# A change to a kernel

A Trainium2 kernel in Tile. Each change is traced through the code before it is run; then its result is given, and at the end why.

## The inputs

From the reference program:

~~~python
D_MODEL = 1024
BATCH = 1
SEQ = 256
DEPTH = 1
N_HEADS = 8
HEAD_DIM = D_MODEL // N_HEADS
ATTN_WIDTH = N_HEADS * HEAD_DIM
CONV_WIDTH = D_MODEL
CONV_KERNEL = 31
MOBA_BLOCK = 256
MOBA_TOPK = 3
Q_CHUNK = 64
D_FF = -(-8 * D_MODEL // (3 * 256)) * 256
EPS = 1e-6
IN_SPLITS = (CONV_WIDTH, CONV_WIDTH, ATTN_WIDTH, ATTN_WIDTH, ATTN_WIDTH, D_MODEL, D_MODEL)
IN_WIDTH = sum(IN_SPLITS)
kernel_name = 'hybrid_conformer_conv_moba_swiglu'
_first_inputs = setup_inputs
_narrow_inputs = setup_inputs
_drawn_inputs = setup_inputs
def setup_inputs(seed: int = 0) -> dict:
    key = jax.random.key(seed)
    ks = jax.random.split(key, 20)
    f32 = jnp.float32
    def nrm(k, shape, fan_in):
        return jax.random.normal(k, shape, f32) * (fan_in ** -0.5)
    def gain(k, shape):
        return 1.0 + 0.01 * jax.random.normal(k, shape, f32)
    def bias(k, shape):
        return 0.01 * jax.random.normal(k, shape, f32)
    return {
        'x': jax.random.normal(ks[0], (BATCH, SEQ, D_MODEL), f32),
        'norm1_g': gain(ks[1], (DEPTH, D_MODEL)),
        'w_in': nrm(ks[2], (DEPTH, D_MODEL, IN_WIDTH), D_MODEL),
        'dw_w': nrm(ks[3], (DEPTH, CONV_KERNEL, CONV_WIDTH), CONV_KERNEL),
        'dw_b': bias(ks[4], (DEPTH, CONV_WIDTH)),
        'conv_ln_g': gain(ks[5], (DEPTH, CONV_WIDTH)),
        'conv_ln_b': bias(ks[6], (DEPTH, CONV_WIDTH)),
        'w_conv_out': nrm(ks[7], (DEPTH, CONV_WIDTH, D_MODEL), CONV_WIDTH),
        'q_norm_g': gain(ks[8], (DEPTH, HEAD_DIM)),
        'k_norm_g': gain(ks[9], (DEPTH, HEAD_DIM)),
        'w_attn_out': nrm(ks[10], (DEPTH, ATTN_WIDTH, D_MODEL), ATTN_WIDTH),
        'w_out': nrm(ks[11], (DEPTH, D_MODEL, D_MODEL), D_MODEL),
        'norm2_g': gain(ks[12], (DEPTH, D_MODEL)),
        'w_ffn_gate': nrm(ks[13], (DEPTH, D_MODEL, D_FF), D_MODEL),
        'w_ffn_up': nrm(ks[14], (DEPTH, D_MODEL, D_FF), D_MODEL),
        'w_ffn_down': nrm(ks[15], (DEPTH, D_FF, D_MODEL), D_FF),
    }
def setup_inputs(seed=0):
    import zlib
    import numpy as np
    out = dict(_first_inputs(seed))
    spreads = {}
    factors = {'norm1_g': 8.0,
     'dw_b': 7.615,
     'conv_ln_g': 8.0,
     'conv_ln_b': 8.0,
     'q_norm_g': 8.0,
     'k_norm_g': 8.0,
     'norm2_g': 8.0}
    for name, (base, spread) in spreads.items():
        noise = np.random.default_rng([zlib.crc32(name.encode()), seed]).standard_normal(out[name].shape)
        drawn = base * np.exp(spread * noise) if base else spread * noise
        out[name] = __import__('jax').numpy.asarray(drawn.astype(out[name].dtype))
    for name, factor in factors.items():
        out[name] = (out[name] * factor).astype(out[name].dtype)
    return out
def setup_inputs(seed=0):
    out = dict(_narrow_inputs(seed))
    wider = {'dw_b': 4.81, 'conv_ln_g': 7.59, 'conv_ln_b': 7.52, 'norm2_g': 4.64}
    for name, times in wider.items():
        mean = out[name].mean()
        out[name] = (mean + times * (out[name] - mean)).astype(out[name].dtype)
    return out
def setup_inputs(seed=0):
    import zlib
    import numpy as np
    out = dict(_drawn_inputs(seed))
    spreads = {}
    factors = {}
    for name, (base, spread) in spreads.items():
        noise = np.random.default_rng([zlib.crc32(name.encode()), seed]).standard_normal(out[name].shape)
        drawn = base * np.exp(spread * noise) if base else spread * noise
        out[name] = __import__('jax').numpy.asarray(drawn.astype(out[name].dtype))
    for name, factor in factors.items():
        out[name] = (out[name] * factor).astype(out[name].dtype)
    return out
~~~

## The kernel

This version passes the check below.

~~~python
from collections import defaultdict
from contextlib import ExitStack
import concourse.bass as bass
import concourse.tile as tile
from concourse import mybir
from concourse.masks import make_identity
from concourse._compat import with_exitstack
F32 = mybir.dt.float32
F32R = mybir.dt.float32r
BF16 = mybir.dt.bfloat16
AF = mybir.ActivationFunctionType
ALU = mybir.AluOpType
PSUM = bass.MemoryType.PSUM
P = 128
D = 1024
S = 256
T = S // P
H = 8
KC = 31
FF = 2816
KD = D // P
KF = FF // P
CW = 512
G = 2
EPS = 1e-6
BIG = 1e30
N_DW = KD * KC
C_DB, C_LG, C_LB, C_G2 = (KD * i for i in range(4))
C_QG = 4 * KD
C_KG = C_QG + 1
C_DW = C_KG + 1
N_PAR = C_DW + N_DW
RAW_BUFS = 5
POOL_FROM, POOL_TO = 12, 60
POOL_EVERY = 2
SPL_BUFS = 8
AHEAD = 6
HEAD_STEP = (0, 3, 6, 9)
SLOT = 2.6
LOW_PART = 1.14
TAP = 0.4
TAP_ALONE = 0.53
LAG = 1.0
REFILL = 2
LEAD = 12
WARM = 10
XG = 16
TABLE_SLOT = 57
class Chunk:
    def __init__(self, name, w, lhs, nk, done):
        self.name, self.w, self.lhs, self.nk, self.done = name, w, lhs, nk, done
        self.acc = None
@with_exitstack
def hybrid_block(ctx: ExitStack, tc: tile.TileContext, x, xT, par, w_in, w_co, w_ao, w_o, w_gu, w_dn, out):
    nc = tc.nc
    cst = ctx.enter_context(tc.tile_pool(name="cst", bufs=1))
    wp = ctx.enter_context(tc.tile_pool(name="wp", bufs=1))
    t8 = ctx.enter_context(tc.tile_pool(name="t8", bufs=2))
    sm = ctx.enter_context(tc.tile_pool(name="sm", bufs=2))
    ps = ctx.enter_context(tc.tile_pool(name="ps", bufs=1, space=PSUM))
    early = ctx.enter_context(ExitStack())
    ea = early.enter_context(tc.tile_pool(name="ea", bufs=1))
    ctx.enter_context(tc.manual_schedule())
    def bank(name, *shape):
        return ps.tile([P, *shape], F32, tag="tr", bufs=2, name=name)
    slots = []
    pre, jobs, post, late = (defaultdict(list) for _ in range(4))
    busy = defaultdict(int)
    pe_side, dve_side = defaultdict(float), defaultdict(float)
    def add(*chunks):
        n = chunks[0].nk // G
        parts = [range(n)] if len(chunks) == 1 else [range(n // 2), range(n // 2, n)]
        for part in parts:
            for c in chunks:
                slots.extend((c, g) for g in part)
    raw, hi, lo = {}, {}, {}
    at = {"dma": 0, "split": 0}
    def parts(i):
        return [slice(j, j + 1) for j in range(G)] if i < 3 else [slice(0, G)]
    def stream_dma(upto):
        while at["dma"] < min(upto, len(slots)):
            i = at["dma"]
            c, g = slots[i]
            raw[i] = wp.tile([P, G, CW], F32, tag="raw", bufs=RAW_BUFS, name=f"raw{i}")
            for part in parts(i):
                if i == 0:
                    load_x(part.start, part.stop)
                (nc.sync if i or part.start else nc.scalar).dma_start(raw[i][:, part, :], c.w[g][:, part, :])
                between(i, part)
            at["dma"] += 1
    def on_pool(i):
        return POOL_FROM <= i < POOL_TO and i % POOL_EVERY == POOL_EVERY - 1
    def stream_split(upto):
        while at["split"] < min(upto, len(slots)):
            i = at["split"]
            hi[i] = wp.tile([P, G, CW], F32R, tag="whi", bufs=SPL_BUFS, name=f"whi{i}")
            lo[i] = wp.tile([P, G, CW], F32R, tag="wlo", bufs=SPL_BUFS, name=f"wlo{i}")
            r = raw.pop(i)
            eng = nc.gpsimd if on_pool(i) else nc.vector
            for part in parts(i):
                if i == 0:
                    split_x(part.start)
                nc.scalar.copy(hi[i][:, part, :], r[:, part, :])
                eng.tensor_sub(lo[i][:, part, :], r[:, part, :], hi[i][:, part, :].bitcast(F32))
            at["split"] += 1
    def pair(name):
        return (
            t8.tile([P, KD, S], F32R, tag="t8h", name=name + "h"),
            t8.tile([P, KD, S], F32R, tag="t8l", name=name + "l"),
        )
    def mm3(c, i, g, t, acc=None, cols=slice(0, CW), first=0, last=None):
        xh, xl = c.lhs()
        acc = c.acc[t] if acc is None else acc
        last = c.nk - 1 if last is None else last
        tok = slice(t * P, (t + 1) * P)
        for j in range(G):
            k = g * G + j
            nc.tensor.matmul(acc, xh[:, k, tok], hi[i][:, j, cols], start=(k == first), stop=False)
            nc.tensor.matmul(acc, xl[:, k, tok], hi[i][:, j, cols], start=False, stop=False)
            nc.tensor.matmul(acc, xh[:, k, tok], lo[i][:, j, cols], start=False, stop=(k == last))
    prm = cst.tile([P, N_PAR], F32, name="prm")
    xt = ea.tile([P, XG + KD * S], F32, tag="vs", name="xt")
    xs = cst.tile([P, T, D], F32, name="xs")
    warm = cst.tile([P, P], BF16, name="warm")
    nc.vector.memset(warm, 0.0)
    tiny = cst.tile([P, 1], F32, name="tiny")
    def load_table(func):
        nc.scalar.activation(tiny, warm[:, :1], func)
    wps = bank("wps", 4, P)
    for _ in range(WARM):
        nc.tensor.matmul(wps, warm, warm[:, None, :].to_broadcast([P, 4, P]), start=True, stop=True)
    ident = cst.tile([P, P], F32, name="ident")
    make_identity(nc, ident)
    ones = cst.tile([P, 1], F32, name="ones")
    nc.gpsimd.memset(ones, 1.0)
    mhalf = cst.tile([P, 8], F32, name="mhalf")
    nc.gpsimd.memset(mhalf, -0.5)
    mone = cst.tile([P, T], F32, name="mone")
    nc.gpsimd.memset(mone, -1.0)
    dist = cst.tile([P, 3, P], F32, name="dist")
    for b, base in ((0, 0), (1, -P), (2, 0)):
        nc.gpsimd.iota(dist[:, b, :], pattern=[[1, P]], base=base, channel_multiplier=-1,
                       allow_small_or_imprecise_dtypes=True)
    for b in (0, 2):
        nc.gpsimd.affine_select(out=dist[:, b, :], in_=dist[:, b, :], compare_op=ALU.is_ge, fill=-BIG,
                                base=0, pattern=[[-1, P]], channel_multiplier=1)
    def rsqrt_mean(o, ss, n, width):
        nc.gpsimd.tensor_scalar(o, ss, 1.0 / n, EPS, op0=ALU.mult, op1=ALU.add)
        nc.gpsimd.tensor_tensor(o, o, mhalf[:, :width], op=ALU.pow)
    xg, aoT, yT, mT, hT = {}, {}, {}, {}, {}
    rstd = cst.tile([P, T], F32, name="rstd")
    rhalf = cst.tile([P, T], F32, name="rhalf")
    rstd2 = cst.tile([P, T], F32, name="rstd2")
    gqs = cst.tile([P, 1], F32, name="gqs")
    def r1(t):
        return rstd[:, t : t + 1]
    cacc, ca = {}, {}
    yt = {}
    bst = sm.tile([P, T, 4, 6], F32, bufs=1, name="bst")
    mv = sm.tile([P, T, 2], F32, bufs=1, name="mv")
    lr = sm.tile([P, T], F32, bufs=1, name="lr")
    chains = [{"j": None, "k": 0, "next": b} for b in range(2)]
    load = {"pe": 0.0, "dve": 0.0, "turn": 0}
    def clear(ch):
        j = ch["next"]
        cv = ch["cv"] = ps.tile([P, KC - 1 + S], F32, tag=f"cv{j % 2}", bufs=1, name=f"cv{j}")
        nc.vector.memset(cv[:, : KC - 1], 0.0)
    def refill(ch):
        j, cv = ch["next"], ch["cv"]
        for t in range(T):
            nc.tensor.transpose(cv[:, KC - 1 + t * P : KC - 1 + (t + 1) * P],
                                ca[j // 2][:, t, (j % 2) * P : (j % 2 + 1) * P], ident)
        cacc[j] = ea.tile([P, S], F32, tag="cacc", bufs=4, name=f"cacc{j}")
        ch["j"], ch["k"], ch["next"] = j, 0, j + 2
    def conv_tap(ch):
        j, k = ch["j"], ch["k"]
        w = prm[:, C_DW + j * KC + k : C_DW + j * KC + k + 1]
        src = ch["cv"][:, k : k + S]
        if k == 0:
            nc.vector.tensor_scalar(cacc[j], src, w, prm[:, C_DB + j : C_DB + j + 1], op0=ALU.mult, op1=ALU.add)
        else:
            nc.vector.scalar_tensor_tensor(cacc[j], src, w, cacc[j], op0=ALU.mult, op1=ALU.add)
        ch["k"] += 1
    def run_taps(slot, until):
        while load["dve"] + TAP <= until:
            live = [ch for ch in chains if ch["j"] is not None]
            if not live:
                return
            load["turn"] += 1
            ch = live[load["turn"] % len(live)]
            if len(live) > 1 and load["turn"] % 3 == 0:
                a, b = chains
                lead = (a["j"] - b["j"] + 1) // 2 * KC + a["k"] - b["k"]
                aim = 0 if a["j"] == KD - 2 else LEAD
                ch = a if lead < aim else b if lead > aim else ch
            conv_tap(ch)
            load["dve"] += TAP if len(live) > 1 else TAP_ALONE
            if ch["k"] == KC:
                j, ch["j"] = ch["j"], None
                want_refill(slot, ch)
                if j % 2:
                    last = j == KD - 1
                    at_ = slot + 3
                    if not last and not busy[slot + REFILL]:
                        at_ = slot + REFILL
                    while not last and busy[at_] > 1:
                        at_ += 1
                    (post if at_ == slot + REFILL else jobs)[at_].append(lambda p=j // 2: norm_stats(p))
                    busy[at_] += at_ != slot + REFILL
                    pe_side[at_] += 0.45
                    dve_side[at_] += 0.7
                    if last:
                        for i in range(4):
                            jobs[at_ + 2 + i // 2].append(lambda i=i: norm_back(2 * i))
    def want_refill(slot, ch):
        j = ch["next"]
        if j < KD and j // 2 in ca:
            clear(ch)
            slot += REFILL
            (jobs if busy[slot] else post)[slot].append(lambda: refill(ch))
            pe_side[slot] += 0.25
            dve_side[slot] += 0.1
    def conv_done(p):
        def done(slot, acc):
            first = slot + (2 if p == 0 else 1)
            def gate():
                a = ea.tile([P, T, 256], F32, tag="ca", bufs=4, name=f"ca{p}")
                for t in range(T):
                    sg = sm.tile([P, 256], F32, tag="e0", name=f"csg{p}{t}")
                    nc.scalar.activation(sg, acc[t][:, :256], AF.Sigmoid, scale=r1(t))
                    nc.vector.scalar_tensor_tensor(a[:, t, :], acc[t][:, 256:], r1(t), sg, op0=ALU.mult, op1=ALU.mult)
                ca[p] = a
                for ch in chains:
                    if ch["j"] is None and ch["next"] // 2 == p:
                        clear(ch)
                        (jobs[first + 2] if p == 0 else post[first]).append(lambda ch=ch: refill(ch))
            pre[first].append(gate)
            dve_side[first] += 0.8
        return done
    def norm_stats(p):
        if not yt:
            yt[0] = ea.tile([P, T, D], F32, tag="yt", name="yt")
        tr = bank(f"ytr{p}", T, 256)
        for t in range(T):
            for j in range(2):
                nc.tensor.transpose(tr[:, t, j * P : (j + 1) * P], cacc[2 * p + j][:, t * P : (t + 1) * P], ident)
        nc.scalar.copy(yt[0][:, :, p * 256 : (p + 1) * 256], tr)
        for t in range(T):
            nc.vector.bn_stats(bst[:, t, p, :], tr[:, t, :])
        if p == KD // 2 - 1:
            norm_scale()
    def norm_scale():
        for t in range(T):
            nc.vector.bn_aggr(mv[:, t, :], bst[:, t])
        rsqrt_mean(lr, mv[:, :, 1], 1, T)
        for t in range(T):
            nc.vector.tensor_scalar(yt[0][:, t, :], yt[0][:, t, :], mv[:, t, 0:1], lr[:, t : t + 1],
                                    op0=ALU.subtract, op1=ALU.mult)
    def norm_back(k2):
        if not yT:
            yT[0] = pair("y")
        yh, yl = yT[0]
        tr = bank(f"yb{k2}", 2, S)
        sl = sm.tile([P, 2, S], F32, tag="u", name=f"sl{k2}")
        for j in range(2):
            for t in range(T):
                nc.tensor.transpose(tr[:, j, t * P : (t + 1) * P],
                                    yt[0][:, t, (k2 + j) * P : (k2 + j + 1) * P], ident)
        for j in range(2):
            k = k2 + j
            nc.scalar.activation(sl[:, j, :], tr[:, j, :], AF.Silu, bias=prm[:, C_LB + k : C_LB + k + 1],
                                 scale=prm[:, C_LG + k : C_LG + k + 1])
        nc.scalar.copy(yh[:, k2 : k2 + 2, :], sl)
        nc.vector.tensor_sub(yl[:, k2 : k2 + 2, :], sl, yh[:, k2 : k2 + 2, :].bitcast(F32))
    vs = {}
    qk = {}
    def normed(name, b):
        def done(slot, acc):
            st = {}
            def squares(t):
                if t == 0:
                    st["sq"] = sm.tile([P, T, 4], F32, tag="sq", name="sq")
                sq = st["sq"]
                for h in range(4):
                    junk = sm.tile([P, P], F32, tag="junk", name="junk")
                    nc.scalar.activation(junk, acc[t][:, h * P : (h + 1) * P], AF.Square, scale=r1(t),
                                         accum_out=sq[:, t, h : h + 1])
            def root():
                m = st["m"] = sm.tile([P, T, 4], F32, tag="m", name="m")
                rsqrt_mean(m.rearrange("p t h -> p (t h)"), st["sq"].rearrange("p t h -> p (t h)"), P, 8)
                for t in range(T):
                    nc.gpsimd.tensor_scalar_mul(m[:, t, :], m[:, t, :], r1(t))
            def scale(t):
                if t == 0:
                    qk[name, b] = ea.tile([P, T, CW], F32, tag=name, name=f"{name}{b}")
                o = qk[name, b]
                eng = nc.gpsimd if name == "k" else nc.vector
                heads = lambda a: a.rearrange("p (h e) -> p h e", e=P)
                nc.vector.tensor_tensor(heads(o[:, t, :]), heads(acc[t]), st["m"][:, t, :, None].to_broadcast([P, 4, P]),
                                  op=ALU.mult)
            late[slot + 1].append(lambda: squares(0))
            late[slot + 2].append(lambda: squares(1))
            late[slot + 2].append(root)
            late[slot + 3].append(lambda: scale(0))
            pre[slot + 4].append(lambda: scale(1))
        return done
    def v_done(b):
        def done(slot, acc):
            def evac(t):
                if not vs:
                    vs[0] = ea.tile([P, T, D], F32, tag="vs", name="vs")
                nc.scalar.activation(vs[0][:, t, b * CW : (b + 1) * CW], acc[t], AF.Copy, scale=r1(t))
            late[slot + 1].append(lambda: evac(0))
            late[slot + 2].append(lambda: evac(1))
            at_ = [slot + 2 + i for i in HEAD_STEP]
            for i in range(4):
                head(at_[i - 1] if i else slot + 1, at_[i], at_[i + 1] + 4 if i < 3 else at_[i] + 5, 4 * b + i)
        return done
    def head(first, slot, end, h):
        hs = slice((h % 4) * P, (h % 4 + 1) * P)
        vh = slice(h * P, (h + 1) * P)
        halves = ((0, slice(0, 1)), (1, slice(1, 3)))
        s = {}
        def turn():
            tq = bank(f"tq{h}", 4, P)
            for i, n in enumerate("qk"):
                for t in range(T):
                    nc.tensor.transpose(tq[:, 2 * i + t, :], qk[n, h // 4][:, t, hs], ident)
            s["q"] = sm.tile([P, S], F32, tag="qT", bufs=4, name=f"qT{h}")
            s["k"] = sm.tile([P, S], F32, tag="kT", bufs=4, name=f"kT{h}")
            nc.scalar.activation(s["q"], tq[:, 0:2, :], AF.Copy, scale=gqs)
            nc.scalar.activation(s["k"], tq[:, 2:4, :], AF.Copy, scale=prm[:, C_KG : C_KG + 1])
        def score():
            s["bias"] = sm.tile([P, 3, P], F32, tag="bias", name=f"bias{h}")
            nc.gpsimd.tensor_scalar_mul(s["bias"], dist, 2.0 ** (-8.0 * (h + 1) / H))
            s["sc"] = bank(f"sc{h}", 4, P)
            nc.tensor.matmul(s["sc"][:, 1:3, :], s["q"][:, P:], s["k"], start=True, stop=True)
            nc.tensor.matmul(s["sc"][:, 0, :], s["q"][:, :P], s["k"][:, :P], start=True, stop=True)
            most()
        def most():
            s["nmx"] = sm.tile([P, T], F32, tag="nmx", name=f"nmx{h}")
            for t, b in halves:
                nc.vector.tensor_tensor_reduce(s["bias"][:, b, :], s["sc"][:, b, :], s["bias"][:, b, :], scale=-1.0,
                                               scalar=3.0e38, op0=ALU.add, op1=ALU.min,
                                               accum_out=s["nmx"][:, t : t + 1])
        def expo():
            p = s["p"] = sm.tile([P, 3, P], F32, tag="p", name=f"p{h}")
            den = s["den"] = sm.tile([P, T], F32, tag="den", name=f"den{h}")
            for t, b in halves:
                nc.scalar.activation(p[:, b, :], s["bias"][:, b, :], AF.Exp, bias=s["nmx"][:, t : t + 1], scale=-1.0,
                                     accum_out=den[:, t : t + 1])
            nc.gpsimd.tensor_tensor(den, den, mone, op=ALU.pow)
        def divide():
            for t, b in halves:
                nc.scalar.activation(s["p"][:, b, :], s["p"][:, b, :], AF.Copy, scale=s["den"][:, t : t + 1])
        def turn_p():
            tp = bank(f"tp{h}", 4, P)
            for i in range(3):
                nc.tensor.transpose(tp[:, i, :], s["p"][:, i, :], ident)
            s["pT"] = sm.tile([P, 3, P], F32, tag="pT", name=f"pT{h}")
            nc.scalar.copy(s["pT"], tp[:, 0:3, :])
        def values():
            if not aoT:
                aoT[0] = pair("ao")
            pv = bank(f"pv{h}", S)
            nc.tensor.matmul(pv, vs[0][:, 0, vh], s["pT"][:, 0:2, :], start=True, stop=False)
            nc.tensor.matmul(pv[:, P:], vs[0][:, 1, vh], s["pT"][:, 2, :], start=False, stop=True)
            nc.scalar.copy(aoT[0][0][:, h, :], pv)
            nc.vector.tensor_sub(aoT[0][1][:, h, :], pv, aoT[0][0][:, h, :].bitcast(F32))
        for i in (first, slot, slot + 4, end):
            busy[i] += 1
        pe_side[first] += 0.45
        pe_side[slot] += 0.65
        pe_side[slot + 4] += 0.35
        pe_side[end] += 0.65
        dve_side[slot] += 0.7
        dve_side[end] += 0.35
        jobs[slot].insert(0, score)
        jobs[first].append(turn)
        pre[slot + 2].append(expo)
        pre[slot + 3].append(divide)
        jobs[slot + 4].append(turn_p)
        jobs[end].append(values)
    sgs = ea.tile([P, 2, T, D], F32, tag="sgs", name="sgs")
    mg = sgs[:, 1]
    def gate_done(i, b):
        def done(slot, acc):
            def evac():
                for t in range(T):
                    nc.scalar.activation(sgs[:, i, t, b * CW : (b + 1) * CW], acc[t], AF.Tanh,
                                         scale=rhalf[:, t : t + 1])
            pre[slot + 1].append(evac)
        return done
    def attn_done(b):
        cols = slice(b * CW, (b + 1) * CW)
        def done(slot, acc):
            def evac():
                for t in range(T):
                    nc.vector.scalar_tensor_tensor(mg[:, t, cols], mg[:, t, cols], 1.0, acc[t],
                                                   op0=ALU.add, op1=ALU.mult)
            late[slot + 1].append(evac)
        return done
    def merge_done(b):
        cols = slice(b * CW, (b + 1) * CW)
        def done(slot, acc):
            def evac():
                for t in range(T):
                    u = sm.tile([P, CW], F32, tag="u", name=f"u{b}{t}")
                    nc.vector.scalar_tensor_tensor(u, sgs[:, 0, t, cols], 1.0, acc[t], op0=ALU.add, op1=ALU.mult)
                    nc.vector.tensor_add(mg[:, t, cols], mg[:, t, cols], u)
            def turn():
                if not mT:
                    mT[0] = pair("m")
                mh, ml = mT[0]
                for k2 in (4 * b, 4 * b + 2):
                    tr = bank(f"mtr{k2}", 2, S)
                    for j in range(2):
                        for t in range(T):
                            nc.tensor.transpose(tr[:, j, t * P : (t + 1) * P],
                                                mg[:, t, (k2 + j) * P : (k2 + j + 1) * P], ident)
                    nc.scalar.activation(mh[:, k2 : k2 + 2, :], tr, AF.Copy, scale=0.5)
                    nc.vector.scalar_tensor_tensor(ml[:, k2 : k2 + 2, :], tr, 0.5, mh[:, k2 : k2 + 2, :].bitcast(F32),
                                                   op0=ALU.mult, op1=ALU.subtract)
            pre[slot + 1].append(evac)
            jobs[slot + 2].append(turn)
        return done
    s2 = sm.tile([P, 128], F32, bufs=1, name="s2")[:, : 2 * T].rearrange("p (t b) -> p t b", b=2)
    def out_done(b):
        cols = slice(b * CW, (b + 1) * CW)
        def done(slot, acc):
            def evac():
                for t in range(T):
                    nc.vector.tensor_add(xs[:, t, cols], xs[:, t, cols], acc[t])
            def turn():
                if not hT:
                    hT[0] = pair("h")
                hh, hl = hT[0]
                for k2 in (4 * b, 4 * b + 2):
                    tr = bank(f"htr{k2}", 2, S)
                    for j in range(2):
                        for t in range(T):
                            nc.tensor.transpose(tr[:, j, t * P : (t + 1) * P],
                                                xs[:, t, (k2 + j) * P : (k2 + j + 1) * P], ident)
                    for j in range(2):
                        k = k2 + j
                        g = prm[:, C_G2 + k : C_G2 + k + 1]
                        nc.scalar.activation(hh[:, k, :], tr[:, j, :], AF.Copy, scale=g)
                        nc.vector.scalar_tensor_tensor(hl[:, k, :], tr[:, j, :], g, hh[:, k, :].bitcast(F32),
                                                       op0=ALU.mult, op1=ALU.subtract)
            def squares():
                for t in range(T):
                    junk = sm.tile([P, CW], F32, tag="u", name="junk2")
                    nc.scalar.activation(junk, xs[:, t, cols], AF.Square, accum_out=s2[:, t, b : b + 1])
                if b:
                    nc.vector.tensor_add(rstd2, s2[:, :, 0], s2[:, :, 1])
                    rsqrt_mean(rstd2, rstd2, D, T)
            pre[slot + 1].append(evac)
            jobs[slot + 2].append(turn)
            late[slot + 2].append(squares)
        return done
    ff = {}
    def ffn_done(c):
        def done(slot, acc):
            f = {}
            def gate():
                for t in range(T):
                    r = rstd2[:, t : t + 1]
                    sg = sm.tile([P, 256], F32, tag="e0", name=f"fs{c}{t}")
                    nc.scalar.activation(sg, acc[t][:, :256], AF.Silu, scale=r)
                    f[t] = sm.tile([P, 256], F32, tag="e1", name=f"f{c}{t}")
                    nc.vector.scalar_tensor_tensor(f[t], acc[t][:, 256:], r, sg, op0=ALU.mult, op1=ALU.mult)
            def turn():
                if not ff:
                    early.close()
                    late_pool = ctx.enter_context(tc.tile_pool(name="ff", bufs=1))
                    ff[0] = (late_pool.tile([P, KF, S], F32R, name="fh"), late_pool.tile([P, KF, S], F32R, name="fl"))
                fh, fl = ff[0]
                k2 = slice(2 * c, 2 * c + 2)
                tr = bank(f"ftr{c}", 2, S)
                for j in range(2):
                    for t in range(T):
                        nc.tensor.transpose(tr[:, j, t * P : (t + 1) * P], f[t][:, j * P : (j + 1) * P], ident)
                nc.scalar.copy(fh[:, k2, :], tr)
                nc.vector.tensor_sub(fl[:, k2, :], tr, fh[:, k2, :].bitcast(F32))
            pre[slot + 1].append(gate)
            jobs[slot + 2].append(turn)
        return done
    def store(b, t, acc, cols=slice(0, CW)):
        to = slice(b * CW + cols.start, b * CW + cols.stop)
        o = sm.tile([P, cols.stop - cols.start], F32, tag="u", name=f"o{b}{t}{cols.start}")
        nc.vector.tensor_add(o, acc, xs[:, t, to])
        nc.sync.dma_start(out[t * P : (t + 1) * P, to], o)
    def down_done(b):
        def done(slot, acc):
            if b == 0:
                late[slot + 1].append(lambda: [store(b, t, acc[t]) for t in range(T)])
        return done
    for p in range(KD // 2):
        add(Chunk(f"conv{p}", w_in[p], lambda: xg[0], KD, conv_done(p)))
    for b in range(2):
        add(Chunk(f"q{b}", w_in[4 + b], lambda: xg[0], KD, normed("q", b)))
        add(Chunk(f"k{b}", w_in[6 + b], lambda: xg[0], KD, normed("k", b)))
        add(Chunk(f"v{b}", w_in[8 + b], lambda: xg[0], KD, v_done(b)))
    for i in range(2):
        for b in range(2):
            add(Chunk(f"g{i}{b}", w_in[10 + 2 * i + b], lambda: xg[0], KD, gate_done(i, b)))
    for b in range(2):
        add(Chunk(f"ao{b}", w_ao[b], lambda: aoT[0], KD, attn_done(b)))
    add(*(Chunk(f"co{b}", w_co[b], lambda: yT[0], KD, merge_done(b)) for b in range(2)))
    add(*(Chunk(f"wo{b}", w_o[b], lambda: mT[0], KD, out_done(b)) for b in range(2)))
    ffn = [Chunk(f"gu{c}", w_gu[c], lambda: hT[0], KD, ffn_done(c)) for c in range(FF // 256)]
    add(*ffn[:2])
    for c in ffn[2:]:
        add(c)
    for b in range(2):
        add(Chunk(f"dn{b}", w_dn[b], lambda: ff[0], KF, down_done(b)))
    xg[0] = pair("xg")
    def xk(k0, k1):
        return xt[:, XG + k0 * S : XG + k1 * S].rearrange("p (k s) -> p k s", s=S)
    def load_x(k0, k1):
        cols = slice(XG + k0 * S if k0 else 0, XG + k1 * S)
        nc.sync.dma_start(xt[:, cols], xT[:, cols])
    def between(i, part):
        if i == 0:
            if part.stop == G:
                load_x(2, 4)
        elif i < KD // 2 - 1 and part.stop == G:
            load_x(2 * i + 2, 2 * i + 4)
    def split_x(k):
        g, one = xt[:, k : k + 1], slice(k, k + 1)
        nc.scalar.activation(xg[0][0][:, one, :], xk(k, k + 1), AF.Copy, scale=g)
        nc.vector.scalar_tensor_tensor(xg[0][1][:, one, :], xk(k, k + 1), g, xg[0][0][:, one, :].bitcast(F32),
                                       op0=ALU.mult, op1=ALU.subtract)
    stream_dma(AHEAD)
    load_table(AF.Sigmoid)
    sq = ea.tile([P, 2, S], F32, tag="yt", name="sq0")
    def square(q):
        if q == 0:
            nc.scalar.activation(sq, xk(0, 2), AF.Square)
            return
        s = sm.tile([P, 2, S], F32, tag="u", name=f"xsq{q}")
        nc.scalar.activation(s, xk(2 * q, 2 * q + 2), AF.Square)
        nc.gpsimd.tensor_add(sq, sq, s)
        if q == KD // 2 - 1:
            nc.gpsimd.tensor_add(sq[:, 0, :], sq[:, 0, :], sq[:, 1, :])
    for i in range(6):
        stream_split(i + 1)
        for k in (2 * i + 2, 2 * i + 3):
            if k < KD:
                split_x(k)
        if i >= 2:
            square(i - 2)
    def first_norm():
        ss = bank("ss", T)
        for t in range(T):
            nc.tensor.matmul(ss[:, t : t + 1], sq[:, 0, t * P : (t + 1) * P], ones, start=True, stop=True)
        nc.vector.tensor_scalar(rstd, ss, 1.0 / D, EPS, op0=ALU.mult, op1=ALU.add)
        nc.gpsimd.tensor_tensor(rstd, rstd, mhalf[:, :T], op=ALU.pow)
        nc.gpsimd.tensor_scalar_mul(rhalf, rstd, 0.5)
        nc.gpsimd.tensor_scalar_mul(gqs, prm[:, C_QG : C_QG + 1], float(P) ** -0.5)
    post[4].append(first_norm)
    late[0].append(lambda: nc.scalar.dma_start(prm, par))
    late[16].append(lambda: nc.scalar.dma_start(xs, x.rearrange("(t p) d -> p t d", p=P)))
    late[TABLE_SLOT].append(lambda: load_table(AF.Silu))
    n = len(slots)
    tail = 3
    split_k = KF - tail * G
    for slot, (c, g) in enumerate(slots):
        for job in pre.pop(slot, ()):
            job()
        if g == 0:
            c.acc = [ps.tile([P, CW], F32, tag="mm", bufs=4, name=f"{c.name}_{t}") for t in range(T)]
        if slot < n - tail:
            mm3(c, slot, g, 0)
        stream_dma(slot + AHEAD + RAW_BUFS)
        stream_split(slot + AHEAD)
        for job in jobs.pop(slot, ()):
            job()
        if slot < n - tail:
            mm3(c, slot, g, 1, last=split_k - 1 if c is slots[-1][0] else None)
            if slot == n - tail - 1:
                nc.vector.tensor_add(xs[:, 1, D - CW :], xs[:, 1, D - CW :], c.acc[1])
            for job in post.pop(slot, ()):
                job()
        elif slot == n - 1:
            for i in range(tail):
                mm3(c, n - tail + i, g - tail + 1 + i, 0)
            store(1, 0, c.acc[0])
            for part in range(2):
                cols = slice(part * CW // 2, (part + 1) * CW // 2)
                end = bank(f"end{part}", CW // 2)
                for i in range(tail):
                    mm3(c, n - tail + i, g - tail + 1 + i, 1, end, cols, first=split_k)
                store(1, 1, end, cols)
        load["pe"] += SLOT + pe_side.get(slot, 0.0)
        load["dve"] = max(load["dve"], load["pe"] - SLOT) + (0.0 if on_pool(slot + AHEAD) else LOW_PART) + dve_side.get(slot, 0.0)
        for job in late.pop(slot, ()):
            job()
        run_taps(slot, load["pe"] + LAG)
        if g == c.nk // G - 1:
            c.done(slot, c.acc)
    assert not (pre or jobs or post or late)
def kernel(**inputs):
    import numpy as np
    import concourse.bacc as bacc
    from concourse.bass_utils import run_bass_kernel_spmd
    def cols(w):
        k, n = w.shape
        return w.reshape(k // (G * P), G, P, n // CW, CW).transpose(3, 0, 2, 1, 4)
    def vec(v):
        return v.reshape(-1, P).T
    i = {name: np.asarray(a) for name, a in inputs.items()}
    x = i["x"].reshape(S, D)
    gate, up = i["w_ffn_gate"][0], i["w_ffn_up"][0]
    gu = np.stack([gate.reshape(D, FF // 256, 256), up.reshape(D, FF // 256, 256)], axis=2).reshape(D, 2 * FF)
    dw = i["dw_w"][0].reshape(KC, KD, P).transpose(2, 1, 0).reshape(P, N_DW)
    par = np.concatenate([vec(i[n][0]) for n in (
        "dw_b", "conv_ln_g", "conv_ln_b", "norm2_g", "q_norm_g", "k_norm_g")] + [dw], axis=1)
    w_in = i["w_in"][0]
    cu, cg = (w_in[:, j * D : (j + 1) * D].reshape(D, KD // 2, 256) for j in range(2))
    conv = np.stack([cg, cu], axis=2).reshape(D, 2 * D)
    w_in = np.concatenate([conv, w_in[:, 2 * D :]], axis=1)
    arrays = {
        "x": x,
        "xT": np.concatenate([vec(i["norm1_g"]), np.zeros((P, XG - KD), np.float32),
                              x.T.reshape(KD, P, S).transpose(1, 0, 2).reshape(P, KD * S)], axis=1),
        "par": par,
        "w_in": cols(w_in),
        "w_co": cols(i["w_conv_out"][0]),
        "w_ao": cols(i["w_attn_out"][0]),
        "w_o": cols(i["w_out"][0]),
        "w_gu": cols(gu),
        "w_dn": cols(i["w_ffn_down"][0]),
    }
    nc = bacc.Bacc("TRN2", target_bir_lowering=False, num_devices=1)
    feed, args = {}, []
    for name, a in arrays.items():
        a = np.ascontiguousarray(a)
        feed[f"in_{name}"] = a
        args.append(nc.dram_tensor(f"in_{name}", a.shape, mybir.dt.from_np(a.dtype), kind="ExternalInput").ap())
    o = nc.dram_tensor("out_0", (S, D), F32, kind="ExternalOutput").ap()
    with tile.TileContext(nc) as tc:
        hybrid_block(tc, *args, o)
    r = run_bass_kernel_spmd(nc, [feed], core_ids=[0])
    return r.results[0]["out_0"].reshape(1, S, D)
~~~

## The check

Each version is built for the chip and then run in the instruction-level simulator with its race detector on. The run must end, and the outputs must be finite and agree with the reference within bounds. A version can fail by a data race, a semaphore race, a deadlock, NaN or inf, wrong values, a read of memory that it has not written, or a refusal by the build. The simulator fills memory that was never written with NaN and refuses most reads of bytes that still belong to an earlier tile. Tile gives a tile its slot at its first write; tiles of one tag take their slots in the order in which the code first writes them, while other ready work may be reordered; a deadlock over slots is found when the kernel is built.

## Change 1, to the kernel above

~~~diff
--- before.py
+++ after.py
@@ -35,7 +35,7 @@
 POOL_EVERY = 2
 SPL_BUFS = 8
 AHEAD = 6
-HEAD_STEP = (0, 3, 6, 9)
+HEAD_STEP = ((0, 3, 6, 9), (0, 3, 5, 7))
 SLOT = 2.6
 LOW_PART = 1.14
 TAP = 0.4
@@ -294,10 +294,9 @@
                 if t == 0:
                     qk[name, b] = ea.tile([P, T, CW], F32, tag=name, name=f"{name}{b}")
                 o = qk[name, b]
-                eng = nc.gpsimd if name == "k" else nc.vector
-                heads = lambda a: a.rearrange("p (h e) -> p h e", e=P)
-                nc.vector.tensor_tensor(heads(o[:, t, :]), heads(acc[t]), st["m"][:, t, :, None].to_broadcast([P, 4, P]),
-                                  op=ALU.mult)
+                for h in range(4):
+                    nc.scalar.activation(o[:, t, h * P : (h + 1) * P], acc[t][:, h * P : (h + 1) * P], AF.Copy,
+                                         scale=st["m"][:, t, h : h + 1])
             late[slot + 1].append(lambda: squares(0))
             late[slot + 2].append(lambda: squares(1))
             late[slot + 2].append(root)
@@ -312,9 +311,9 @@
                 nc.scalar.activation(vs[0][:, t, b * CW : (b + 1) * CW], acc[t], AF.Copy, scale=r1(t))
             late[slot + 1].append(lambda: evac(0))
             late[slot + 2].append(lambda: evac(1))
-            at_ = [slot + 2 + i for i in HEAD_STEP]
+            at_ = [slot + 2 + i for i in HEAD_STEP[b]]
             for i in range(4):
-                head(at_[i - 1] if i else slot + 1, at_[i], at_[i + 1] + 4 if i < 3 else at_[i] + 5, 4 * b + i)
+                head(slot + 1 + i, at_[i], at_[i + 1] + 4 if i < 3 else at_[i] + 5, 4 * b + i)
         return done
     def head(first, slot, end, h):
         hs = slice((h % 4) * P, (h % 4 + 1) * P)
~~~

### Trace

1. The hunks:
 - `HEAD_STEP` becomes a pair of tuples, (0, 3, 6, 9) for b=0 and (0, 3, 5, 7) for b=1.
 - `scale(t)` drops `eng`, `heads` and one VectorE `tensor_tensor`. It gains four ScalarE activations per t, `AF.Copy` with `scale=st["m"][:, t, h : h + 1]`, from `acc[t]` (PSUM tag mm) to tag "q" or "k" (one buffer).
 - `v_done` indexes `HEAD_STEP[b]`, and head i's `first` becomes `slot + 1 + i`. This moves `turn`, `score`, `expo`, `divide`, `turn_p` and `values`, so tags qT, kT, tr, bias, nmx, p, den and pT, plus `busy`, `pe_side` and `dve_side`.

2. Names. `eng` and `heads` were local to `scale`. `HEAD_STEP` is read only in `v_done`, where b is 0 or 1. The loop name `h` shadows nothing live. Closed.

3. Slot numbers. A KD chunk takes 4 slots: conv 0–15, q0 16–19, k0 20–23, v0 24–27, q1 28–31, k1 32–35, v1 36–39, g chunks 40–55, ao 56–63, co from 64. `done` runs at 19, 23, 27, 31, 35 and 39.

4. Is the new activation legal? The input `acc[t][:, h * P : (h + 1) * P]` is fp32 PSUM [128,128]. The output is fp32 SBUF, 128 columns inside the 512 of `o[:, t, :]`. The scale is an fp32 [P,1] SBUF slice. The Trainium skill's ScalarE page allows a [128,1] pointer scale and lists copy as a filler function in every table set, and its PSUM page gives ScalarE read access to PSUM. The four h values cover columns 0–511 once, and both t values are called, so `qk` is fully written. The multiply is the same fp32 product as before.

5. Is m complete before the activation? `root` runs in `late[slot + 2]`, after both `squares` calls; GpSimd writes m there, and `scale(0)` follows in `late[slot + 3]`. The cross-engine wait is Tile's, from the tracked access to m. For q1: squares at 32 and 33, root at 33, scale at late[34] and pre[35]. Tags m and sq have two buffers, and q and k alternate: q1's m needs q0's, last read at pre[23]. Closed.

6. Accumulators: mm has four buffers, two per chunk. v1 at slot 36 takes q1's pair, last read at pre[35]; g00 at 40 takes k1's pair, last read at pre[39]. Both reads precede in code order.

7. Does the single "q" buffer create a cycle, now that ScalarE writes it? `qk["q",1]` is first written at late[34]. Formerly head 3's `turn` ran at jobs[35], after that write. On ScalarE such an order would matter, because `turn` drains its bank through `nc.scalar.activation(s["q"], ...)` behind the blocked write. The new `first` values for b=0 are 28, 29, 30 and 31, so the last transpose of `qk["q",0]` is at 31, before 34. The "k" buffer is rewritten at late[38], also after 31. The third hunk removes the hazard the second would have met. For b=1, `first` is 40 to 43, and k1 is complete at pre[39].

8. qT and kT live longer. For b=0 they are written at 28, 29, 30, 31 and read by `score` at 29, 32, 35, 38: four live, `bufs=4`. For b=1 the writes at 40, 41, 42, 43 reuse buffers whose scores ended at 29, 32, 35, 38. In jobs[29], `insert(0, score)` puts score0 before turn1. Each turn precedes its own score. No wait looks forward.

9. The b=1 heads, with at_ = 41, 44, 46, 48:
 - expo in pre 43, 46, 48, 50; divide in pre 44, 47, 49, 51; turn_p in jobs 45, 48, 50, 52; values in jobs 48, 50, 52, 53.
 - bias and nmx (two buffers): head 6 at 46 needs head 4, freed at 43; head 7 at jobs[48] needs head 5, freed at pre[46].
 - den: head 6 at pre[48] needs head 4 (44); head 7 at 50 needs head 5 (47).
 - p: head 6 at pre[48] needs head 4's turn_p at 45; head 7 at pre[50] needs head 5's at jobs[48].
 - pT: head 6 at 50 needs values4 at 48; head 7 at 52 needs values5 at 50.
 Every release precedes the next first write in code order.

10. Crowded jobs and the two "tr" banks. jobs[48] is score7, values4, turn_p5. tp5 takes the bank of sc7, whose only readers are the reductions in `most()`, issued within `score`. pv4 is read within `values`. jobs[42] is values2, turn_p3, turn6, and pT3 needs values1 at 39. All readers of a tr tile are issued in the same function, before the next `bank` call, so no circular wait arises.

11. Does aoT still arrive in time? values7 is at 53, formerly 55; ao0 starts at 56. `vs` for b=1 is written at late[40] and late[41], and values4 reads it at 48. Closed.

12. Does changed bookkeeping push the convolution past its consumer? co0 reads `yT[0]` at 64, and the first `norm_back` is five slots after tap 248, so the taps must end by slot 58. Taps start at slot 7 with about nine. Thereafter a slot gives about 2.03 units (2.6 less an average 0.57). The cost is 248 × 0.4 = 99.2, plus roughly 7 for single-chain stretches, and the eight heads add about 8.4 net. The end falls near slot 55 or 56. Per-head totals of `pe_side` and `dve_side` are unchanged and land by 53 rather than 55, so the end does not move later by this estimate. k 4–7 land one slot later and are not read before 68. This is a hand estimate, not an exact run.

13. Placement of `norm_stats`: new `busy` values above 1 run consecutively only at 41, 42, 43 (2, 3, 2), so a shift is at most three slots, to 44. cacc has four buffers, and chain 0 reaches j+4 about nine slots after chain 1 finishes j+1 under `LEAD = 12`. The transposes still come first. An even column finishes before its odd partner, or within the later slots before `norm_stats`. No fault found, with small residual risk.

14. Weighing. PSUM use stays at mm 4 + tr 2 + cv 2 = 8 banks, and SBUF tags are unchanged in size. The riskiest new access is ScalarE's first write of `qk["q",1]` at late[34] into a single buffer; `head(slot + 1 + i, ...)` closes it by ending the old reads at slot 31. The remaining doubt is the shifted tap schedule. The forecast is a pass.

Verdict before the run: it passes the check (chance of passing: 90 in 100).

### Result

The version passed the check.

## Why change 1 passed

A near version deadlocked:

~~~text
DeadlockException: Deadlock detected!
Tile q1_1201 (needed by I-1202, InstActivation from kernel.py::298) is waiting for a slot of tag 'q' of pool 'ea' (bufs=1); all of that tag's slots are held by q0_779.
Tile raw45_1226 (needed by I-1227, InstDMACopy from kernel.py::88) is waiting for a slot of tag 'raw' of pool 'wp' (bufs=5); all of that tag's slots are held by raw40_1040, raw41_1066, raw42_1097, raw43_1128, raw44_1189.
Tile v1_0_1245 (needed by I-1247, InstMatmult from kernel.py::118) is waiting for a slot of tag 'mm' of pool 'ps' (bufs=4); all of that tag's slots are held by k1_0_1089, k1_1_1090, q1_0_953, q1_1_954.
[cut]
~~~

From that version to this one:

~~~diff
--- before.py
+++ after.py
@@ -36,5 +36,5 @@
 SPL_BUFS = 8
 AHEAD = 6
-HEAD_STEP = ((0, 4, 8, 12), (3, 6, 9, 12))
+HEAD_STEP = ((0, 3, 6, 9), (0, 3, 5, 7))
 SLOT = 2.6
 LOW_PART = 1.14
@@ -314,5 +314,5 @@
             at_ = [slot + 2 + i for i in HEAD_STEP[b]]
             for i in range(4):
-                head(at_[i - 1] if i else at_[0] - 1, at_[i], at_[i + 1] + 4 if i < 3 else at_[i] + 5, 4 * b + i)
+                head(slot + 1 + i, at_[i], at_[i + 1] + 4 if i < 3 else at_[i] + 5, 4 * b + i)
         return done
     def head(first, slot, end, h):
@@ -504,5 +504,6 @@
         for b in range(2):
             add(Chunk(f"g{i}{b}", w_in[10 + 2 * i + b], lambda: xg[0], KD, gate_done(i, b)))
-    add(*(Chunk(f"ao{b}", w_ao[b], lambda: aoT[0], KD, attn_done(b)) for b in range(2)))
+    for b in range(2):
+        add(Chunk(f"ao{b}", w_ao[b], lambda: aoT[0], KD, attn_done(b)))
     add(*(Chunk(f"co{b}", w_co[b], lambda: yT[0], KD, merge_done(b)) for b in range(2)))
     add(*(Chunk(f"wo{b}", w_o[b], lambda: mT[0], KD, out_done(b)) for b in range(2)))
~~~

The place most easily broken is the single buffer of tag "q". `qk["q",1]` is first written by `scale(0)` in `late[34]`, and needs `qk["q",0]` released, meaning head 3's `turn` must have transposed it.

Here `head(slot + 1 + i, ...)` with v0 done at 27 puts the four turns in jobs 28, 29, 30 and 31, all earlier in code order.

In the near version, `(0, 4, 8, 12)` gives `at_` 29, 33, 37, 41, and `at_[i - 1] if i else at_[0] - 1` gives turns at 28, 29, 33 and 37. Head 3's transposes at 37 stand on TensorE behind v1's matmuls from slot 36. Those need an mm slot, held by `q1_0`, `q1_1`, `k1_0` and `k1_1`; q1's pair is freed only by the `scale` activations, which wait for q0. The message prints these links: q1_1201 behind q0_779, and v1_0_1245 behind the q1 and k1 tiles. The raw45 wait is likely a consequence.

The unchanged kernel was protected by `(0, 3, 6, 9)`: its last turn was at 35, after the write but ahead of v1 at 36. The rule comes from the code and message: the old tile's last reader must not stand behind work that needs the new tile's write.

On a chip. No chip run of this version is shown, and a pass in the simulator leaves that open.

The trace in hindsight. The forecast was right. Step 7 decided it, with turns at 28 to 31 before the write at `late[34]`.

Step 7 is false in "The third hunk removes the hazard the second would have met". With `at_[i - 1]` and `(0, 3, 6, 9)`, head 3's turn falls at 35. Releasing q0 needs only its TensorE transposes, not the ScalarE drain named there, and they precede v1 at 36; score 2 and this turn, the first bank users in jobs[35], take the two tr banks. The drain closes no cycle. That mixed version was not run. The real cycle, through the mm slots held by q1, was not named.

Steps 12 and 13 rested on a hand estimate of the taps; the pass settles that yT and the column tiles arrive in time. Step 12's average of 0.57 holds only through slot 53: from slot 54 `on_pool(slot + AHEAD)` is false, so every slot is charged the full 1.14 and gives about 1.46.

Step 8 overcounts in "four live": score 0 runs in jobs[29] ahead of turn 1, so at most three of the qT and kT tiles are live at once, and its conclusion stands.

To carry over. When a change moves the last readers of a one-buffer tile, place them against the next tile's first write and against the first matmul that needs an accumulator which that write frees.
